# A change to a kernel

A Trainium2 kernel in raw Bass. Each change is traced through the code before it is run; then its result is given, and at the end why.

## The inputs

From the reference program:

~~~python
D_MODEL = 1024
BATCH = 1
SEQ = 1024
DEPTH = 1
D_MIX = D_MODEL
HY_WIDTH = D_MIX // 4
LRU_WIDTH = D_MIX // 4
MLA_HEADS = 8
MLA_V_DIM = (D_MIX - HY_WIDTH - LRU_WIDTH) // MLA_HEADS
MLA_NOPE_DIM = MLA_V_DIM
MLA_ROPE_DIM = MLA_V_DIM // 2
MLA_KV_LORA = 4 * MLA_V_DIM
MLA_Q_LORA = 12 * MLA_V_DIM
ROPE_THETA = 10000.0
Q_BLOCK = 128
HY_ORDER = 2
HY_SHORT_CONV = 3
HY_POS_EMB = 33
HY_FILTER_FFN = 64
HY_FAST_DECAY = 0.3
HY_SLOW_DECAY = 1.5
HY_DECAY_TARGET = 1e-2
LRU_BLOCKS = 4
LRU_BLOCK_WIDTH = LRU_WIDTH // LRU_BLOCKS
LRU_CONV = 4
LRU_C = 8.0
N_EXPERTS = 16
EC_CAPACITY_FACTOR = 2
EXPERT_FF = D_MODEL
EPS = 1e-5
IN_SIZES = [(HY_ORDER + 1) * HY_WIDTH, LRU_WIDTH, LRU_WIDTH, MLA_Q_LORA, MLA_KV_LORA, MLA_ROPE_DIM]
N_IN = sum(IN_SIZES)
IN_SPLITS = [int(v) for v in np.cumsum(IN_SIZES)[:-1]]
kernel_name = "hybrid_hyena_rglru_mla_ecmoe_encoder"
F32 = jnp.float32
~~~

The reference program's inputs, by name, type and shape:

~~~text
x: float32 [1, 1024, 1024]
ln_in_g: float32 [1024]
ln_in_b: float32 [1024]
w_in: float32 [1, 1024, 2336]
hy_conv_w: float32 [1, 3, 768]
hy_conv_b: float32 [1, 768]
hy_ffn_w1: float32 [1, 33, 64]
hy_ffn_b1: float32 [1, 64]
hy_sin_f1: float32 [1, 64]
hy_ffn_w2: float32 [1, 64, 64]
hy_ffn_b2: float32 [1, 64]
hy_sin_f2: float32 [1, 64]
hy_ffn_w3: float32 [1, 64, 1024]
hy_skip: float32 [1, 2, 256]
lru_conv_w: float32 [1, 4, 256]
lru_conv_b: float32 [1, 256]
lru_wa: float32 [1, 2, 4, 64, 64]
lru_ba: float32 [1, 2, 256]
lru_wx: float32 [1, 2, 4, 64, 64]
lru_bx: float32 [1, 2, 256]
lru_lambda: float32 [1, 2, 256]
mla_q_norm_g: float32 [1, 768]
mla_w_uq: float32 [1, 768, 768]
mla_kv_norm_g: float32 [1, 256]
mla_w_ukv: float32 [1, 256, 1024]
group_norm_g: float32 [1, 1024]
w_out: float32 [1, 1024, 1024]
ln_mix_g: float32 [1, 1024]
ln_mix_b: float32 [1, 1024]
router_w: float32 [1, 1024, 16]
exp_w_gate: float32 [1, 16, 1024, 1024]
exp_w_up: float32 [1, 16, 1024, 1024]
exp_w_down: float32 [1, 16, 1024, 1024]
ln_ffn_g: float32 [1, 1024]
ln_ffn_b: float32 [1, 1024]
~~~

## The kernel

This version passes the check below. Parts that the changes do not touch are left out, as marked.

~~~python
import numpy as np
import concourse.bass as bass
from concourse import mybir
from contextlib import ExitStack
F32 = mybir.dt.float32
F32R = mybir.dt.float32r
U32 = mybir.dt.uint32
ALU = mybir.AluOpType
ACT = mybir.ActivationFunctionType
AX = mybir.AxisListType
P = 128
D = 1024
T = 1024
KT = D // P
TT = T // P
HALF = 512
HYW = D // 4
LRW = D // 4
NH, DV, DR = 8, 64, 32
# ... lines 20 to 35 left out
C_GN, C_LG, C_LB, N_PAR = 54, 62, 70, 78
# ... lines 37 to 70 left out
def encoder(nc, A, out):
    ctx = ExitStack()
    with ctx:
# ... lines 74 to 106 left out
        par = mem(352, 80)
# ... lines 108 to 159 left out
        wq = mem(26576, 6, NH * DV)
        wqr = mem(29648, 6, NH * DR)
        wk, wv = mem(31184, 2, NH * DV), mem(32208, 2, NH * DV)
# ... lines 163 to 166 left out
        v_at = mem(9168, TT, NH * DV)
# ... lines 168 to 170 left out
        q_at = [mem(13264, NH // 2, T, p1=DQ), mem(976, NH // 2, T, p1=DQ)]
        k_at = [mem(19408, NH // 2, T, p1=DV), mem(33744, NH // 2, T, p1=DV)]
# ... lines 173 to 178 left out
        wout_in = mem(48080, 2, D)
        wout = [parts(at, D) for at in (19408, 21456, 976, 33744, 3024, 35792)] + [qs[0], ks[0]]
# ... lines 181 to 227 left out
        s_qkp = sem("head_split_pool")
        s_qk, s_nm, s_exp, s_tr = sem("scores_psum"), sem("neg_max"), sem("exp_done"), sem("max_turned")
        s_k1, s_max = sem("key_ones"), sem("rough_scores_psum")
        s_pa, s_sum, s_oi = sem("probs_added"), sem("prob_sums"), sem("sums_inverse")
        s_mr, s_pv, s_ot, s_ov = sem("max_row"), sem("pv_psum"), sem("o_copied"), sem("o_done")
        s_on = sem("o_scale")
# ... lines 234 to 236 left out
        s_wo, s_woh, s_wol = s_x[2:4], sem("w_out_high"), sem("w_out_split")
# ... lines 238 to 245 left out
        s_wc, s_wcu = [sem(f"expert_w_ld{c}") for c in range(WC)], sem("expert_w_used")
        s_ie, s_xe = sem("expert_idx"), [sem(f"xe_gathered{i}") for i in range(2)]
        s_xep, s_xea, s_xev = sem("xe_turned"), sem("xeT_act"), sem("xeT_dve")
        s_whi, s_wlo = sem("expert_w_high"), sem("expert_w_split")
        s_sil, s_hid = sem("silu_done"), sem("hidden_done")
        s_ht, s_hta, s_htv = sem("hid_turned"), sem("hidT_act"), sem("hidT_dve")
        s_yea, s_yev, s_sc = sem("ye_act"), sem("ye_dve"), sem("scattered")
        s_fx, s_out = s_wc[0:TT], sem("out_stored")
        s_xf = sem("final_psum")
        s_fg, s_fi, s_fn, s_fo = sem("final_gained"), sem("final_inverse"), sem("final_normed"), sem("final_done")
        s_dve, s_act, s_pool = sem("dve_chain"), sem("act_chain"), sem("pool_chain")
        def links(eng, chain):
            count = [0]
            def link(ins):
                count[0] += 1
                ins.then_inc(chain, 1)
                eng.wait_ge(chain, count[0])
            return link
        def tokens(ap):
            return ap.rearrange("(t p) d -> p t d", p=P)
        def rows(ap):
            return ap.rearrange("(k p) n -> p k n", p=P)
        def flat(ap3):
            return ap3.rearrange("p a b -> p (a b)")
        def reverse(m, a, b):
            return u_hy[:, m % 2, T - 1 - a:T - 1 - b:-1]
        w_in = rows(A["w_in"][0])
        x_tok, xh_tok, x1_tok, acc_tok = tokens(A["x"][0]), tokens(xhat_dram), tokens(x1_dram), tokens(acc_dram)
        out_tok = tokens(out[0])
        LR0, CQ0, KV0, KR0 = 3 * HYW, 3 * HYW + 2 * LRW, 3 * HYW + 2 * LRW + QL, 3 * HYW + 2 * LRW + QL + KVL
        PROJ = ([(P * m, P) for m in range(10)] + [(KV0 + P * m, P) for m in range(2)] + [(KR0, DR)]
                + [(CQ0 + P * m, P) for m in range(6)])
        N_HY, I_LR, I_LG, I_KV, I_KR, I_CQ = 6, 6, 8, 10, 12, 13
        CHUNKS = [(256 * c, 256) for c in range(5)] + [(KV0, 256), (KR0, DR)] + [(CQ0 + 256 * c, 256) for c in range(3)]
        LAST = [1, 3, 5, 7, 9, 11, 12, 14, 16, 18]
        def chunk_of(i):
            return min(c for c in range(len(CHUNKS)) if LAST[c] >= i)
        def proj_bank(i):
            return 2 * (i % 2) if i < N_HY else 6 if i < I_LG else 4 + 2 * (i % 2)
        def proj_before(i):
            return max([j for j in range(i) if proj_bank(j) == proj_bank(i)], default=None)
        def dve_reads(i):
            return sum(j not in (I_LG, I_LG + 1, I_KR) for j in range(i + 1))
        def act_read(i):
            if i in (I_KV, I_KV + 1):
                return s_sq, i - I_KV + 1
            return (s_sq, i - I_CQ + 3) if i >= I_CQ else (s_pja, min(i, I_KV) + 1)
        HEADS = [("key", i) for i in range(4)] + [("rope", 0), ("query", 0), ("rope", 1), ("query", 1), ("query", 2), ("query", 3)]
        U_HEAD0 = HEADS.index(("query", 0))
        N_UNIT = NH * TT
        SUMS = 10
# ... lines 297 to 308 stand in the diff
        def hy_bank(m):
            return 0 if m == N_HY - 1 else 4
        def spectra_bank(jt):
            return 0 if jt % 2 else 4
        def x1_count(i):
            return i + 1 + (i == TT - 1)
        def heads_bank(u):
            return 4 + 2 * (u % 2)
        def dve_heads(u):
            return sum(kind != "rope" for kind, _ in HEADS[:u + 1])
        block = ctx.enter_context(nc.Block())
        @block.sync
        def _(sp):
            sp.dma_start(mem(0, 256), A["c_tab"]).then_inc(s_tab, 16)
            for i in range(2):
                sp.dma_start(xr_in[:, i, :], x_tok[:, i, :]).then_inc(s_x[i], 16)
            for at, src in ((C_HYW, A["hy_conv_w"][0].rearrange("k (m p) -> (k m) p", p=P)),
                            (C_HYB, A["hy_conv_b"][0].rearrange("(m p) -> m p", p=P)),
                            (C_LRW, A["lru_conv_w"][0].rearrange("k (m p) -> (k m) p", p=P)),
                            (C_LRB, A["lru_conv_b"][0].rearrange("(m p) -> m p", p=P)),
                            (C_BA, A["lru_ba"][0].rearrange("k (m p) -> (k m) p", p=P)),
                            (C_BX, A["lru_bx"][0].rearrange("k (m p) -> (k m) p", p=P)),
                            (C_LAM, A["lru_lambda"][0].rearrange("k (m p) -> (k m) p", p=P)),
                            (C_QG, A["mla_q_norm_g"][0].rearrange("(m p) -> m p", p=P)),
                            (C_KVG, A["mla_kv_norm_g"][0].rearrange("(m p) -> m p", p=P)),
                            (C_GN, A["group_norm_g"][0].rearrange("(m p) -> m p", p=P)),
                            (C_LG, A["ln_in_g"].rearrange("(m p) -> m p", p=P)),
                            (C_LB, A["ln_in_b"].rearrange("(m p) -> m p", p=P))):
                sp.dma_start(prow[at:at + src.shape[0], :], src).then_inc(s_par, 16)
            for i, name in enumerate(("hy_ffn_b1", "hy_sin_f1", "hy_ffn_b2", "hy_sin_f2")):
                sp.dma_start(frow[i:i + 1, :], A[name]).then_inc(s_par, 16)
            def load_w(c):
                c0, w = CHUNKS[c]
                sp.dma_start(win_w[c][:, :, 0:w], w_in[:, :, c0:c0 + w]).then_inc(s_w[c % 3], 16)
            for i in range(2, 4):
                sp.dma_start(xr_in[:, i, :], x_tok[:, i, :]).then_inc(s_x[i], 16)
            load_w(0)
            for i in range(4, TT):
                sp.wait_ge(s_x[i % 4], 16)
                sp.dma_start(xr_in[:, i, :], x_tok[:, i, :]).then_inc(s_x[i % 4], 16)
            sp.wait_ge(s_tab, 16)
            for dst, src in ((pos_t, A["c_pos"]), (w1, A["hy_ffn_w1"][0]), (w2, A["hy_ffn_w2"][0]), (w3, A["hy_ffn_w3"][0])):
                sp.dma_start(dst, src).then_inc(s_tab, 16)
            load_w(1)
            sp.dma_start(win, rows(A["c_win"])).then_inc(s_tab, 16)
            load_w(2)
            for i in range(TT):
                sp.wait_ge(s_xn, i + 1)
                sp.dma_start(xh_tok[:, i, :], xr_in[:, i, :]).then_inc(s_xst, 16)
            sp.wait_ge(s_xst, 16 * TT)
            sp.wait_ge(s_xp, TT)
# ... lines 360 to 368 left out
            for part in range(2):
                g = slice(2, 8) if part else slice(0, 2)
# ... lines 371 to 389 left out
            for dst, name, n_k, d0 in ((wq, "mla_w_uq", 6, 0), (wqr, "mla_w_uq", 6, DV), (wk, "mla_w_ukv", 2, 0), (wv, "mla_w_ukv", 2, DV)):
                w = dst.shape[2] // NH
                for k in range(n_k):
                    src = A[name][0, P * k:P * k + P, :].rearrange("p (h n) -> p h n", h=NH)[:, :, d0:d0 + w]
                    sp.dma_start(dst[:, k, :].rearrange("p (h n) -> p h n", h=NH), src).then_inc(s_mw, 16)
# ... lines 395 to 401 left out
            for k in range(KT):
                if k >= 2:
                    sp.wait_ge(s_wol, k - 1)
                sp.dma_start(wout_in[:, k % 2, :], A["w_out"][0, P * k:P * k + P, :]).then_inc(s_wo[k % 2], 16)
            sp.wait_ge(s_sum, 4 * NH - 4)
# ... lines 407 to 410 left out
            sp.wait_ge(s_sum, 4 * NH - 1)
            sp.dma_start(xres[:, 0, :], xh_tok[:, 0, :]).then_inc(s_xh[0], 16)
            sp.wait_ge(s_sum, 4 * NH)
# ... lines 414 to 452 left out
                sp.wait_ge(s_fo, i + 1)
                sp.dma_start(out_tok[:, i, :], fin[:, i, :]).then_inc(s_out, 16)
            sp.wait_ge(s_out, 16 * TT)
        @block.gpsimd
        def _(pool):
            link = links(pool, s_pool)
            pool.memset(eps, EPS).then_inc(s_eps, 1)
            for nt in range(8):
                pool.wait_ge(s_hw, nt + 1)
                fwd, bwd = hw[:, nt % 2, 0:HALF], hw[:, nt % 2, HALF:]
                if nt == 0:
                    link(pool.memset(bwd[0:1, :], 0.0))
                pool.tensor_tensor(hf[:, nt, 0, :], fwd, bwd, ALU.add)
                pool.tensor_tensor(hf[:, nt, 1, :], fwd, bwd, ALU.subtract).then_inc(s_hab, 1)
            pool.wait_ge(s_z, 8)
            pool.memset(lruw, 0.0).then_inc(s_zero, 1)
            def add_squares(n, done):
                pool.wait_ge(s_sq, n + 1)
                pool.tensor_tensor(sqa, sqa, sq, ALU.add).then_inc(s_sqa, 1)
                pool.wait_ge(s_sqa, done)
            add_squares(1, 1)
            for n in range(3, 8):
                add_squares(n, n - 1)
            add_squares(9, 7)
            def head_low(h, part):
                pool.wait_ge(s_qkh, 2 * h + 3 + part)
                if part == 0:
                    _, lo, hi = qs[h % 2]
                    pool.tensor_tensor(lo[0:DQ, :], q_at[h // 4][:, h % 4, :], hi[0:DQ, :], ALU.subtract).then_inc(s_qkp, 1)
                else:
                    _, lo, hi = ks[h % 2]
                    pool.tensor_tensor(lo[0:DV, :], k_at[h // 4][:, h % 4, :], hi[0:DV, :], ALU.subtract).then_inc(s_qkp, 1)
            def add_pair(q):
                pool.wait_ge(s_exp, 2 * q + 2)
                if q >= 2:
                    pool.wait_ge(s_sum, q - 1)
                b = 2 * (q % 2)
                pool.tensor_tensor(p_pair[q % 2], p_at[:, b, :], p_at[:, b + 1, :], ALU.add).then_inc(s_pa, 1)
            for h in range(NH):
                if h == 0:
                    add_pair(0)
                    add_pair(1)
                    head_low(1, 0)
                    head_low(1, 1)
                for n in range(TT * h, TT * h + TT):
                    if n % 2 == 0 and n >= 4:
                        add_pair(n // 2)
                    if h and h + 1 < NH and n % TT in (1, 3):
                        head_low(h + 1, n % TT // 2)
                    if n in WOUT_AT:
                        k = WOUT_AT.index(n)
# ... lines 504 to 510 stand in the diff
                        g, c = divmod(m, 2)
                        pool.wait_ge(s_yh, m + 1)
                        pool.tensor_tensor(y_lo[g][:, c, :], (yT_hy, hs)[g][:, c, :], y_hi32[g][:, c, :], ALU.subtract).then_inc(s_yl, 1)
            def heads_out_low(i):
                pool.wait_ge(s_oh, i + 1)
                if i >= 2:
                    pool.wait_ge(s_mix, i - 1)
                pool.tensor_tensor(ya_lo[:, i % 2], yT_at[:, :, P * i:P * i + P], ya_hi32[:, i % 2], ALU.subtract).then_inc(s_ol, 1)
            def residual(i):
                res = xres[:, i % 2, :]
                pool.wait_ge(s_xh[i % 2], 32 + 16 * (i // 2 + 1))
                link(pool.tensor_tensor(res, res, gin, ALU.mult))
                pool.tensor_tensor(res, res, bin_, ALU.add).then_inc(s_res, 1)
            pool.wait_ge(s_gb, 32)
            residual(0)
            heads_out_low(0)
            heads_out_low(1)
            residual(1)
            for i in range(2, TT):
                residual(i)
                heads_out_low(i)
            def gather_first(e):
                pool.indirect_dma_start(xe[:, e, :], None, x1_dram,
                                        bass.IndirectOffsetOnAxis(ap=idx_t[:, e:e + 1], axis=0)).then_inc(s_xe[e], 16)
            def gather(e, n):
                copied, col = 2 * e + 2, slice(e, e + 1) if isinstance(e, int) else bass.ds(e, 1)
                pool.tensor_copy(idx_e[:, n:n + 1], idx_t[:, col]).then_inc(s_ie, 1)
                pool.tensor_copy(gate_e[:, n % 2:n % 2 + 1], gate_t[:, col]).then_inc(s_ie, 1)
                pool.wait_ge(s_ie, copied)
                if not isinstance(e, int):
                    pool.tensor_tensor(idle[:, 0:1], eps, eps, ALU.add)
                pool.indirect_dma_start(xe[:, n % 2, :], None, x1_dram,
                                        bass.IndirectOffsetOnAxis(ap=idx_e[:, n:n + 1], axis=0)).then_inc(s_xe[n % 2], 16)
            def finish(e, n, more):
                pool.wait_ge(s_yea, e + 1)
                pool.wait_ge(s_yev, e + 1)
                if more:
                    gather(e + 2, (n + 2) % 4)
                if not (isinstance(e, int) and e == 0):
                    pool.wait_ge(s_sc, 16 * e)
                if not isinstance(e, int):
                    pool.tensor_tensor(idle[:, 1:2], eps, eps, ALU.add)
                pool.indirect_dma_start(acc_dram, bass.IndirectOffsetOnAxis(ap=idx_e[:, n:n + 1], axis=0),
                                        ye[:, n % 2, :], None, compute_op=ALU.add).then_inc(s_sc, 16)
            for c in range(WS):
                _, lo, hi = wsplit[c]
                pool.wait_ge(s_whi, c + 1)
                pool.tensor_tensor(flat(lo), wraw[:, c], flat(hi), ALU.subtract).then_inc(s_wlo, 1)
            for i in range(2):
                pool.wait_ge(s_x1st[i], 16 * TT // 2)
                pool.wait_ge(s_acst[i], 16 * TT // 2)
# ... lines 562 to 578 left out
        def _(act):
            link = links(act, s_act)
            a = act.activation
            def sines(layer):
                for j in range(2):
                    act.wait_ge(s_arg, 2 * layer + j + 1)
                    h = slice(HALF * j, HALF * j + HALF)
# ... lines 586 to 589 left out
            def x_copy(p, k):
                if k == 0:
                    act.wait_ge(s_xp, 2 * p + 2)
                a(xT[:, k, 256 * p:256 * p + 256], bank(turn_bank(p) + k // 2)[:, 256 * (k % 2):256 * (k % 2) + 256], ACT.Identity,
                  scale=par[:, C_LG + k:C_LG + k + 1], bias=par[:, C_LB + k:C_LB + k + 1]).then_inc(s_xT, 1)
# ... lines 595 to 604 left out
            def hy_copy(m):
                act.wait_ge(s_ut, 2 * m + 1)
                a(g_hy[:, m // 2, :, 0, P * (m % 2):P * (m % 2) + P],
                  bank(hy_bank(m)).rearrange("p (i c) -> p i c", i=4), ACT.Copy).then_inc(s_uta, 1)
            def hy_centre(m):
# ... lines 610 to 613 left out
                for dst, src in ((u_hy[:, m % 2, 0:HALF], y[:, HALF:]), (reverse(m, 0, HALF), y[:, 0:HALF])):
                    ins = a(dst, src, ACT.Identity, scale=par[:, C_HYW + 6 + m:C_HYW + 7 + m], bias=par[:, C_HYB + m:C_HYB + m + 1])
# ... lines 616 to 630 left out
            for jt in range(4):
# ... lines 632 to 634 left out
                a(fodd[:, 0, :], bank(spectra_bank(jt) + 1), ACT.Copy).then_inc(s_fodd, 1)
                a(fodd[:, 1, :], bank(spectra_bank(jt) + 3), ACT.Copy).then_inc(s_fodd, 1)
            def odd_copies(o):
                for i in range(4):
# ... lines 639 to 641 left out
                    a(odd, bank(i)[:, HYW:], ACT.Copy).then_inc(s_od, 1)
            def lr_centre(c):
                act.wait_ge(s_pj, I_LR + c + 1)
                a(xr[:, c, :], bank(6, 2), ACT.Identity, scale=par[:, C_LRW + 4 + c:C_LRW + 5 + c],
                  bias=par[:, C_LRB + c:C_LRB + c + 1]).then_inc(s_pja, 1)
# ... lines 647 to 652 left out
            a(hsd, hss, ACT.Sqrt, scale=1.0 / HYW, bias=eps).then_inc(s_hsd, 1)
            link(a(spt[:, 0, :], par[:, C_LAM:C_LAM + 4], ACT.Abs))
            a(spt[:, 1, :], spt[:, 0, :], ACT.Exp, scale=-1.0).then_inc(s_spa, 1)
# ... lines 656 to 659 left out
            for c in range(2):
                act.wait_ge(s_hyT, c + 1)
                a(yT_hy[:, c, HALF:T], bank(2 * c), ACT.Copy)
                a(yT_hy[:, c, HALF - 1::-1], bank(2 * c + 1), ACT.Copy).then_inc(s_hyc, 1)
            def gates(q):
# ... lines 665 to 669 left out
                for j in range(2):
                    act.wait_ge(s_gmm, 2 * q + j + 1)
                    h = slice(HALF * j, HALF * j + HALF)
                    a(lx_[:, h], bank(1), ACT.Sigmoid, bias=par[:, C_BX + q:C_BX + q + 1])
                    a(lt_[:, h], bank(0), ACT.Sigmoid, bias=par[:, C_BA + q:C_BA + q + 1]).then_inc(s_gact, 1)
            def gate_rates(q):
                la_, lt_ = la[:, q % 2, :], lt[:, q % 2, :]
                act.wait_ge(s_gact, 2 * q + 2)
                a(la_, lt_, ACT.Exp, scale=nsp8[:, q:q + 1])
                a(lt_, lt_, ACT.Tanh, scale=sp8[:, q:q + 1]).then_inc(s_lact, 1)
# ... lines 680 to 688 left out
            def rms_root(dst, n, k):
                act.wait_ge(s_ssq, n)
                a(dst, bank(2, 2), ACT.Sqrt, scale=1.0 / k, bias=eps).then_inc(s_rsd, 1)
            def values_copy(t):
                act.wait_ge(s_vmm, t + 1)
                a(v_at[:, t, :], bank(t % 2), ACT.Copy).then_inc(s_va, 1)
# ... lines 695 to 707 left out
            a(kr[DV:P, :], bank(proj_bank(I_KR), 2, DV, P), ACT.Copy).then_inc(s_pja, 1)
# ... lines 709 to 723 left out
            def heads_copy(u):
# ... lines 725 to 733 left out
                a(dst, src, ACT.Copy, scale=1.0 if kind == "key" else SCALE).then_inc(s_hpa, 1)
            def head_high(h, part):
                if h >= 2:
                    act.wait_ge(s_qk, TT * (h - 1))
                if part == 0:
                    a(qs[h % 2][0][0:DQ, :], q_at[h // 4][:, h % 4, :], ACT.Copy).then_inc(s_qkh, 1)
                else:
                    a(ks[h % 2][0][0:DV, :], k_at[h // 4][:, h % 4, :], ACT.Copy).then_inc(s_qkh, 1)
            def rotary_high(slot):
                a(ks[slot][0][DV:DQ, :], kr[DV:DQ, :], ACT.Copy).then_inc(s_qkh, 1)
            def probs(n):
                h, kb = divmod(n, TT)
                act.wait_ge(s_qk, n + 1)
                if n >= 4:
                    act.wait_ge(s_pv, n - 3)
                    act.wait_ge(s_pa, n // 2 - 1)
                a(p_at[:, n % 4, :], bank(2 * (n % 2), 2), ACT.Exp).then_inc(s_exp, 1)
            def key_ones(slot):
                a(ks[slot][0][DQ:DR1, :].rearrange("p (a b) -> p a b", a=8), ones[DQ:DR1, :].unsqueeze(1).to_broadcast([TT, 8, 128]),
                  ACT.Copy).then_inc(s_k1, 1)
            def o_copy(h):
                act.wait_ge(s_pv, TT * (h + 1))
                if h >= 2:
                    act.wait_ge(s_ov, 2 * h - 2)
                a(o_raw[:, h % 2, :], bank(6), ACT.Copy).then_inc(s_ot, 1)
            for u in range(len(HEADS)):
                heads_copy(u)
                if u == U_HEAD0:
                    act.wait_ge(s_hpa, U_HEAD0 + 1)
                    act.wait_ge(s_hpv, dve_heads(U_HEAD0))
                    act.wait_ge(s_pj, len(PROJ))
                    act.wait_ge(s_qro, 1)
                    for step in (lambda: head_high(0, 0), lambda: head_high(0, 1), lambda: rotary_high(0), lambda: key_ones(0)):
                        step()
            act.wait_ge(s_hp, len(HEADS))
            act.wait_ge(s_hpa, len(HEADS))
            act.wait_ge(s_hpv, dve_heads(len(HEADS) - 1))
            act.wait_ge(s_qro, 2)
            for n in range(N_UNIT):
                h, kb = divmod(n, TT)
                if h and kb == 0:
                    o_copy(h - 1)
                probs(n)
                if n == 0:
                    rotary_high(1)
                if n == 1:
                    head_high(1, 0)
                if n == 2:
                    head_high(1, 1)
                    key_ones(1)
                if h + 2 < NH and kb == 7:
                    head_high(h + 2, 0)
                    head_high(h + 2, 1)
# ... lines 787 to 793 stand in the diff
                    act.wait_ge(s_qkp, 6)
                    act.wait_ge(s_rb, 3)
                    a(y_hi[g][:, c, :], (yT_hy, hs)[g][:, c, :], ACT.Copy).then_inc(s_yh, 1)
            o_copy(NH - 1)
            def heads_out(i):
                act.wait_ge(s_ov, N_OUT + i // 2 + 1)
                if i >= 2:
                    act.wait_ge(s_mix, i - 1)
                o = yT_at[:, :, P * i:P * i + P]
                a(ya_hi[:, i % 2], o, ACT.Copy).then_inc(s_oh, 1)
                a(o_sq[:, i % 2], o, ACT.Square).then_inc(s_sq, 1)
            def heads_root(i):
                act.wait_ge(s_ssq, ROWS + i + 1)
                a(asd[:, i:i + 1], bank(7)[:, i:i + 1], ACT.Sqrt, scale=1.0 / (NH * DV), bias=eps).then_inc(s_rsd, 1)
            heads_out(0)
            heads_out(1)
            def router_exp(i):
                act.wait_ge(s_rm, i + 1)
                a(aff[:, i % 4, 32 * (i // 4):32 * (i // 4) + NE], bank(6)[:, NE * (i % 2):NE * (i % 2) + NE], ACT.Exp, bias=rmx[:, i % 2:i % 2 + 1],
                  accum_out=rsm[:, i % 2:i % 2 + 1]).then_inc(s_re, 1)
            def x1_copy(i):
                act.wait_ge(s_x1p, 2 * i + 1)
                if i >= 2:
                    act.wait_ge(s_lg, i - 1)
                a(x1T[i % 2][:, 0:HALF], bank(4), ACT.Copy).then_inc(s_x1ta, 1)
            def mix_root(i):
                act.wait_ge(s_st, TT + i + 1)
                a(sd[:, i % 2:i % 2 + 1], mv[:, i % 2, 1:2], ACT.Sqrt, bias=eps).then_inc(s_sd, 1)
            def acc_start(i):
                act.wait_ge(s_x1, x1_count(i))
                if i >= 2:
                    act.wait_ge(s_acst[i % 2], 16 * (i // 2))
                a(accb[:, i % 2, :], x1t[:, i % 2, :], ACT.Copy, scale=ALPHA).then_inc(s_acc, 1)
                act.wait_ge(s_acc, i + 1)
                act.dma_start(acc_tok[:, i, :], accb[:, i % 2, :]).then_inc(s_acst[i % 2], 16)
            for i in range(TT):
                if i:
                    x1_copy(i - 1)
                heads_root(i)
                if i >= 2:
                    router_exp(i - 2)
                if i + 2 < TT:
                    heads_out(i + 2)
                mix_root(i)
                if i + 1 < TT:
                    acc_start(i)
            router_exp(TT - 2)
            x1_copy(TT - 1)
            router_exp(TT - 1)
            acc_start(TT - 1)
            def high(e, c):
# ... lines 845 to 847 left out
                a(flat(wsplit[c % WS][0]), wraw[:, c], ACT.Copy).then_inc(s_whi, 1)
            def turned(dst, b, bank_, event, n, done):
                act.wait_ge(event, n)
                a(flat(dst[0])[:, HALF * b:HALF * b + HALF], bank(bank_), ACT.Copy).then_inc(done, 1)
            def expert(e, slot, first, last):
                for c in range(WC):
# ... lines 854 to 863 left out
                    if c >= 10 and last:
                        act.wait_ge(s_wcu, WC * e + (c + 1))
                        cols = slice(HALF * (c - 10), HALF * (c - 10) + HALF)
                        a(yef[0][:, cols], bank(c - 4), ACT.Copy, scale=gate_e[:, slot:slot + 1]).then_inc(s_yea, 1)
                    elif c == 10:
# ... lines 869 to 871 left out
                        a(ye[:, slot, 0:HALF], bank(6), ACT.Copy, scale=gate_e[:, slot:slot + 1]).then_inc(s_yea, 1)
# ... lines 873 to 889 left out
            for i in range(TT):
# ... lines 891 to 894 left out
                a(fin[:, i, :], fin[:, i, :], ACT.Copy, scale=fin_rstd[:, i:i + 1]).then_inc(s_fn, 1)
        @block.tensor
        def _(pe):
# ... lines 898 to 1145 left out
            def rough(h, qt, b):
                q, k = qs[h % 2][0], ks[h % 2][0]
                for j in range(2):
                    ins = mm(bank(b + j), q[0:DQ, P * qt:P * qt + P], k[0:DQ, HALF * j:HALF * j + HALF], start=True, stop=True)
# ... lines 1150 to 1153 left out
            def rough_first(qt):
                if qt == 0:
                    pe.wait_ge(s_qkh, 3)
                if qt >= 2:
                    pe.wait_ge(s_nm, qt - 1)
                if qt == 3:
                    pe.wait_ge(s_qro, 2)
                rough(0, qt, 2 * (qt % 2))
            for u, (kind, i) in enumerate(HEADS):
# ... lines 1163 to 1193 left out
                for qt in ROUGH_AFTER.get(u, ()):
                    rough_first(qt)
            def rough_next(h, qt):
                if qt == 0:
                    pe.wait_ge(s_qkh, 2 * h + 4)
                    pe.wait_ge(s_mr, h)
                pe.wait_ge(s_nm, TT * h + qt)
                rough(h, qt, 4)
            def scores(n):
# ... lines 1203 to 1209 left out
                elif kb == 0:
                    pe.wait_ge(s_k1, 2)
                    pe.wait_ge(s_qkl, 4)
                    pe.wait_ge(s_qkp, 2 * h)
                    pe.wait_ge(s_mr, h + 1)
                if n >= 2:
                    pe.wait_ge(s_exp, n - 1)
                q, k = qs[h % 2], ks[h % 2]
                kc = slice(P * kb, P * kb + P)
                for j in range(2):
                    out_, qc = bank(2 * (n % 2) + j), slice(HALF * j, HALF * j + HALF)
                    mm(out_, k[0][0:DR1, kc], q[0][0:DR1, qc], start=True, stop=False)
                    mm(out_, k[0][0:DQ, kc], q[1][0:DQ, qc], start=False, stop=False)
                    ins = mm(out_, k[1][0:DQ, kc], q[0][0:DQ, qc], start=False, stop=True)
                ins.then_inc(s_qk, 1)
            def pv(n):
                h, kb = divmod(n, TT)
                pe.wait_ge(s_exp, n + 1)
                if h and kb == 0:
                    pe.wait_ge(s_ot, h)
                for j in range(2):
                    ins = mm(bank(6, 1, DV * j, DV * j + DV), v_at[:, kb, DV * h:DV * h + DV], p_at[:, n % 4, HALF * j:HALF * j + HALF],
                             start=(kb == 0), stop=(kb == TT - 1))
                ins.then_inc(s_pv, 1)
            def sum_pair(q):
                h, m = divmod(q, 4)
                pe.wait_ge(s_pa, q + 1)
                if h and m == 0:
                    pe.wait_ge(s_ov, 2 * h)
                for j in range(2):
                    ins = mm(bank(7, 1, DV * j, DV * j + DV), ones[:, 0:DV], p_pair[q % 2][:, HALF * j:HALF * j + HALF],
                             start=(m == 0), stop=(m == 3))
                ins.then_inc(s_sum, 1)
            scores(0)
            pe.wait_ge(s_hpa, len(HEADS))
            pe.wait_ge(s_hpv, dve_heads(len(HEADS) - 1))
            scores(1)
            for h in range(NH):
                more = h + 1 < NH
                for m in range(4):
                    n = TT * h + 2 * m
                    slots = (ROUGH_AT if h else ROUGH_AT_0) if more else {}
                    if m < 3:
                        for i in range(2):
                            scores(n + 2 + i)
                            for qt in slots.get((m, i), ()):
                                rough_next(h + 1, qt)
                        if m == 0 and h:
                            sum_pair(4 * h - 1)
                    elif more:
                        max_turn(h + 1)
# ... lines 1261 to 1271 stand in the diff
                    scores(TT * h + TT + 1)
            sum_pair(4 * NH - 1)
            def x1_turn(i):
                for b in range(2):
                    pe.wait_ge(s_x1, i + 1 if b == 0 else x1_count(i))
                    if i:
                        pe.wait_ge((s_x1ta, s_x1tv)[b], i)
                    for k in range(4):
                        ins = pe.transpose(bank(4 + b)[:, P * k:P * k + P], x1t[:, i % 2, HALF * b + P * k:HALF * b + P * k + P], ident)
                    ins.then_inc(s_x1p, 1)
            def logits(i):
                if i == 0:
                    pe.wait_ge(s_rw, 48 + 16)
                else:
                    pe.wait_ge(s_re, i)
                pe.wait_ge(s_x1ta, i + 1)
                for k in range(KT):
                    if k == KT // 2:
                        pe.wait_ge(s_x1tv, i + 1)
                    ins = mm(bank(6)[:, NE * (i % 2):NE * (i % 2) + NE], x1T[i % 2][:, P * k:P * k + P], rw[:, k, :], start=(k == 0), stop=(k == KT - 1))
                ins.then_inc(s_lg, 1)
            pe.wait_ge(s_wol, KT)
            pe.wait_ge(s_yl, 4)
            def mix_half(b0, j, k, high, low, first, last):
                out_, cols = bank(b0 + j), slice(HALF * j, HALF * j + HALF)
                mm(out_, high, wout[k][0][:, cols], start=first, stop=False)
                mm(out_, high, wout[k][1][:, cols], start=False, stop=False)
                return mm(out_, low, wout[k][0][:, cols], start=False, stop=last)
            def mix(b0, k, high, low, first, last):
                mix_half(b0, 0, k, high, low, first, last)
                return mix_half(b0, 1, k, high, low, first, last)
            for i in range(TT):
                if i:
                    pe.wait_ge(s_mxau, i)
                for k in range(4):
                    ins = mix(0, k, y_hi[k // 2][:, k % 2, P * i:P * i + P], y_lo[k // 2][:, k % 2, P * i:P * i + P], k == 0, k == 3)
                ins.then_inc(s_mxa, 1)
                if i:
                    x1_turn(i - 1)
                pe.wait_ge(s_sq, SUMS + i + 1)
                if i == 0:
                    pe.wait_ge(s_ov, N_OUT + 4)
                else:
                    pe.wait_ge(s_rsd, ROOTS + i)
                for c in range(4):
                    ins = mm(bank(7)[:, i:i + 1], o_sq[:, i % 2, c, :], ones[:, 0:1], start=(c == 0), stop=(c == 3))
                ins.then_inc(s_ssq, 1)
                pe.wait_ge(s_ol, i + 1)
                if i:
                    pe.wait_ge(s_mixu, i)
                if i + 1 < TT:
# ... lines 1323 to 1402 left out
            for i in range(TT):
# ... lines 1404 to 1410 left out
                for j in range(2):
                    pe.wait_ge(s_yev, NE + j)
                    out_, pick_i, cols = bank(2 * (i % 4) + j), picks[:, P * i:P * i + P], slice(HALF * j, HALF * j + HALF)
                    mm(out_, pick_i, yef[0][:, cols], start=False, stop=False)
                    ins = mm(out_, pick_i, yef[1][:, cols], start=False, stop=True)
                ins.then_inc(s_xf, 1)
        @block.vector
        def _(v):
# ... lines 1419 to 1450 left out
            v.tensor_copy(par[:, 0:N_PAR], bank(0)[:, 0:N_PAR]).then_inc(s_parc, 1)
# ... lines 1452 to 1468 left out
            def hy_taps(m):
                v.wait_ge(s_pja, m + 1)
                u, y = u_hy[:, m % 2, :], bank(proj_bank(m), 2)
                w0, w2 = par[:, C_HYW + m:C_HYW + m + 1], par[:, C_HYW + 12 + m:C_HYW + 13 + m]
# ... lines 1473 to 1517 left out
            def lr_taps(c):
                v.wait_ge(s_pja, I_LR + c + 1)
                x, y = xr[:, c, :], bank(6, 2)
                w = [par[:, C_LRW + 2 * k + c:C_LRW + 2 * k + c + 1] for k in range(4)]
# ... lines 1522 to 1578 left out
            link(ts(r_, par[:, C_LAM:C_LAM + 4], -1.0, 0.0, ALU.mult, ALU.max))
# ... lines 1580 to 1604 left out
            latent(I_KV, ckv[:, 0, :], par[:, C_KVG:C_KVG + 1])
            scan(1)
            latent(I_KV + 1, ckv[:, 1, :], par[:, C_KVG + 1:C_KVG + 2])
# ... lines 1608 to 1619 left out
            latent(I_CQ, cq[:, 0, :], par[:, C_QG:C_QG + 1])
            scan(3)
            for c in range(1, 6):
                latent(I_CQ + c, cq[:, c, :], par[:, C_QG + c:C_QG + c + 1])
# ... lines 1624 to 1631 left out
                v.wait_ge(s_hp, u + 1)
                ts(at[0:DV, (2 * i + 1) % 4, :], bank(heads_bank(u), 2, DV, P), 1.0 if kind == "key" else SCALE, None, ALU.mult).then_inc(s_hpv, 1)
            def rope(i):
                v.wait_ge(s_krm, 2 + i)
                tt(rtmp, bank(2, 2), sin_t, ALU.mult)
                link(tt(qrope, qrope, cos_t, ALU.mult))
                for h in range(4):
                    rows_ = slice(DR * h, DR * h + DR)
                    ins = tt(q_at[i][DV:DQ, h, :], qrope[rows_, :], rtmp[rows_, :], ALU.add)
                ins.then_inc(s_qro, 1)
            def head_low(h, part):
                v.wait_ge(s_qkh, 1 + part)
                if part == 0:
                    _, lo, hi = qs[h % 2]
                    tt(lo[0:DQ, :], q_at[h // 4][:, h % 4, :], hi[0:DQ, :], ALU.subtract).then_inc(s_qkl, 1)
                else:
                    _, lo, hi = ks[h % 2]
                    tt(lo[0:DV, :], k_at[h // 4][:, h % 4, :], hi[0:DV, :], ALU.subtract).then_inc(s_qkl, 1)
            def row_max(h, qt, b):
                v.wait_ge(s_max, TT * h + qt + 1)
                v.tensor_reduce(nm[:, h % 2, qt:qt + 1], bank(b, 2), AX.X, ALU.max, negate=True).then_inc(s_nm, 1)
            def max_rows(h):
                v.wait_ge(s_tr, h + 1)
                m8, eye = bank(0 if h == 0 else 4)[0:TT, 0:P], ident[0:TT, 0:TT]
                tt(qs[h % 2][0][DQ:DR1, :].rearrange("p (a b) -> p a b", a=TT), m8.unsqueeze(1).to_broadcast([TT, TT, P]),
                   eye.unsqueeze(2).to_broadcast([TT, TT, P]), ALU.mult).then_inc(s_mr, 1)
            def rotary_low(slot):
                v.wait_ge(s_qkh, 3 + slot)
                _, lo, hi = ks[slot]
                tt(lo[DV:DQ, :], kr[DV:DQ, :], hi[DV:DQ, :], ALU.subtract).then_inc(s_qkl, 1)
            for u, (kind, i) in enumerate(HEADS):
                if kind != "rope":
                    heads_copy(u)
                if u == U_HEAD0 + 2:
                    row_max(0, 2, 0)
                if u and HEADS[u - 1][0] == "rope":
                    rope(HEADS[u - 1][1])
                if u == U_HEAD0 - 1:
                    v.wait_ge(s_rsd, 3)
                    link(v.reciprocal(rb_lru, rb_lru))
                    for c in range(2):
                        ins = tt(hs[:, c, :], hs[:, c, :], rb_lru, ALU.mult)
                    ins.then_inc(s_rb, 1)
                if u == U_HEAD0 + 1:
                    head_low(0, 0)
                    head_low(0, 1)
                    rotary_low(0)
                for qt in ROUGH_AFTER.get(u, ()):
                    row_max(0, qt, 2 * (qt % 2))
                if u == len(HEADS) - 2:
                    for qt in ROUGH_WITHIN.values():
# ... lines 1683 to 1695 stand in the diff
            for h in range(NH):
                more = h + 1 < NH
                slots = (ROUGH_AT if h else ROUGH_AT_0) if more else {}
# ... lines 1699 to 1718 stand in the diff
                b = i % 2
                v.wait_ge(s_lg, i + 1)
                v.tensor_reduce(rmx[:, b:b + 1], bank(6)[:, NE * b:NE * b + NE], AX.X, ALU.max, negate=True).then_inc(s_rm, 1)
            def router_share(i):
                b = i % 2
                v.wait_ge(s_re, i + 1)
                link(v.reciprocal(rri[:, b:b + 1], rsm[:, b:b + 1]))
                e_ = aff[:, i % 4, 32 * (i // 4):32 * (i // 4) + NE]
                ts(e_, e_, rri[:, b:b + 1], None, ALU.mult).then_inc(s_aff, 1)
            def x1_copy(i):
                v.wait_ge(s_x1p, 2 * i + 2)
                if i >= 2:
                    v.wait_ge(s_lg, i - 1)
                v.tensor_copy(x1T[i % 2][:, HALF:], bank(5)).then_inc(s_x1tv, 1)
            link(v.memset(aff, 0.0))
            for i in range(TT):
                b = i % 2
                x = x1t[:, b, :]
                v.wait_ge(s_mxa, i + 1)
                v.wait_ge(s_res, i + 1)
                if i >= 2:
                    v.wait_ge(s_x1st[b], 16 * (i // 2))
                    v.wait_ge(s_acc, i - 1)
                    v.wait_ge(s_x1p, 2 * (i - 1))
                stt(x, xres[:, b, :], ALPHA, bank(0, 2), ALU.mult, ALU.add).then_inc(s_mxau, 1)
                if i:
                    x1_copy(i - 1)
                if i >= 2:
                    router_max(i - 2)
                v.wait_ge(s_rsd, ROOTS + i + 1)
                v.reciprocal(ars[:, i:i + 1], asd[:, i:i + 1]).then_inc(s_on, 1)
                if i >= 2:
                    router_share(i - 2)
                v.wait_ge(s_on, i + 1)
                v.wait_ge(s_mxau, i + 1)
                if i + 1 < TT:
                    v.wait_ge(s_mix, i + 1)
                    stt(x, bank(2, 2), ars[:, i:i + 1], x, ALU.mult, ALU.add).then_inc(s_mixu, 1)
                    v.wait_ge(s_mixu, i + 1)
                    stats(x, st[:, b, :], mv[:, b, :]).then_inc(s_st, 1)
                    v.wait_ge(s_sd, TT + i + 1)
                    v.wait_ge(s_gb, 64)
                    link(v.reciprocal(rstd[:, b:b + 1], sd[:, b:b + 1]))
                    link(stt(x, x, mv[:, b, 0:1], gmix, ALU.subtract, ALU.mult))
                    stt(x, x, rstd[:, b:b + 1], bmix, ALU.mult, ALU.add).then_inc(s_x1, 1)
            halves = [slice(0, HALF), slice(HALF, D)]
            for j, h in enumerate(halves):
                v.wait_ge(s_mix, TT + j)
                ins = stt(x[:, h], bank(2 + j), ars[:, TT - 1:TT], x[:, h], ALU.mult, ALU.add)
                if j == 0:
                    link(ins)
# ... lines 1770 to 1814 left out
            def turned(dst, b, bank_, high_done, n, done):
                v.wait_ge(high_done, n)
                h = slice(HALF * b, HALF * b + HALF)
                tt(flat(dst[1])[:, h], bank(bank_), flat(dst[2])[:, h], ALU.subtract).then_inc(done, 1)
            def expert(e, slot, first, last):
                for c in range(WC):
# ... lines 1821 to 1836 left out
                    if c >= 10 and last:
                        v.wait_ge(s_yea, NE - 1 + c - 9)
                        cols = slice(HALF * (c - 10), HALF * (c - 10) + HALF)
                        stt(yef[1][:, cols], bank(c - 4), gate_e[:, slot:slot + 1], yef[2][:, cols], ALU.mult, ALU.subtract).then_inc(s_yev, 1)
# ... lines 1841 to 1882 left out
~~~

## The check

Each version is built for the chip and then run in the instruction-level simulator with its race detector on. The run must end, and the outputs must be finite and agree with the reference within bounds. A version can fail by a data race, a semaphore race, a deadlock, NaN or inf, wrong values, a read of memory that it has not written, or a refusal by the build. The simulator fills memory that was never written with NaN and refuses most reads of bytes that still belong to an earlier tile. The race detector takes semaphore waits and drains, with what follows from them, as order. Queue order serves between TensorE's matmuls and transposes, except in the row-tile case below; on another engine it does not order a compute instruction's write after an earlier compute instruction's read, whatever the distance. It also counts as data races, when nothing orders them, two engines on one PSUM bank and 32-partition quadrant, reads included; two matmuls from different row tiles of one tiling mode into one bank and quadrant; and two Pool instructions in which different Q7 cores both read or both write the same 16 partitions, the cores being counted from each operand's start partition. A wait on an engine's compute instruction covers its earlier compute instructions. Most reads of SBUF or PSUM bytes last written under another tensor's name are refused, padding included.

## Change 1, to the kernel above

~~~diff
--- before.py
+++ after.py
@@ -297,12 +297,12 @@
         ROWS = 3
         ROOTS = 3
         N_OUT = 2 * (NH - 1)
-        WOUT_AT = [TT * h + qt for h, qt in ((3, 2), (3, 5), (5, 2), (5, 5), (6, 2), (6, 5), (7, 2), (7, 5))]
-        GROUPS_AT = [TT * h + qt for h, qt in ((2, 5), (2, 6), (4, 5), (4, 6))]
+        WOUT_AT = [TT * h + qt for h, qt in ((3, 2), (3, 3), (5, 2), (5, 3), (6, 2), (6, 3), (7, 2), (7, 3))]
+        GROUPS_AT = [TT * h + qt for h, qt in ((2, 6), (2, 7), (4, 2), (4, 3))]
         ROUGH_AFTER = {U_HEAD0 + 1: (0, 1), U_HEAD0 + 3: (3, 4)}
         ROUGH_WITHIN = {(U_HEAD0 + 4, 0): 5, (U_HEAD0 + 4, 1): 6, (U_HEAD0 + 4, 2): 7}
         ROUGH_AT = {(0, 0): (0,), (0, 1): (1,), (0, 2): (2,), (1, 0): (3,), (1, 1): (4,), (1, 2): (5,), (2, 0): (6,), (2, 1): (7,)}
-        ROUGH_AT_0 = {(0, 2): (0,), (1, 0): (1,), (1, 1): (2,), (1, 2): (3, 4), (2, 0): (5,), (2, 1): (6,), (2, 2): (7,)}
+        ROUGH_AT_0 = {(0, 2): (0,), (1, 0): (1,), (1, 1): (2,), (1, 2): (3,), (2, 0): (4,), (2, 1): (5,), (2, 2): (6,), (2, 3): (7,)}
         DR1 = DQ + TT
         def turn_bank(pair):
             return 0 if pair == 1 else 4
@@ -504,7 +504,7 @@
                         _, lo, hi = wout[k]
                         pool.wait_ge(s_woh, k + 1)
                         w = wout_in[:, k % 2, :]
-                        link(pool.tensor_scalar(w, w, par[:, C_GN + k:C_GN + k + 1], None, ALU.mult))
+                        pool.wait_ge(s_qkp, min(2 * h + 1 + (n % TT >= 3), 2 * NH - 2))
                         pool.tensor_tensor(lo, w, hi, ALU.subtract).then_inc(s_wol, 1)
                     if n in GROUPS_AT:
                         m = GROUPS_AT.index(n)
@@ -787,7 +787,9 @@
                 if n in WOUT_AT:
                     k = WOUT_AT.index(n)
                     act.wait_ge(s_wo[k % 2], 32 + 16 * (k // 2 + 1))
-                    a(wout[k][0], wout_in[:, k % 2, :], ACT.Copy, scale=par[:, C_GN + k:C_GN + k + 1]).then_inc(s_woh, 1)
+                    w = wout_in[:, k % 2, :]
+                    link(a(w, w, ACT.Copy, scale=par[:, C_GN + k:C_GN + k + 1]))
+                    a(wout[k][0], w, ACT.Copy).then_inc(s_woh, 1)
                 if n in GROUPS_AT:
                     m = GROUPS_AT.index(n)
                     g, c = divmod(m, 2)
@@ -1261,11 +1263,13 @@
                     if m == 2:
                         sum_pair(4 * h)
                         sum_pair(4 * h + 1)
+                        for qt in slots.get((2, 2), ()):
+                            rough_next(h + 1, qt)
                     if m == 3:
                         sum_pair(4 * h + 2)
                     pv(n)
                     pv(n + 1)
-                    for qt in slots.get((m, 2), ()):
+                    for qt in slots.get((m, 2 if m < 2 else 3), ()):
                         rough_next(h + 1, qt)
                 if more:
                     scores(TT * h + TT)
@@ -1683,13 +1687,13 @@
                         row_max(0, qt, 2 * (qt % 2))
                     max_rows(0)
             def sums_inverse(h, c):
-                cols = slice(256 * c, 256 * c + 256)
+                cols = slice(P * c, P * c + P)
                 if c == 0:
                     v.wait_ge(s_sum, 4 * h + 4)
                 v.reciprocal(bank(7)[:, cols], bank(7)[:, cols]).then_inc(s_oi, 1)
             def o_scale(h, j, c0, c1):
                 v.wait_ge(s_ot, h + 1)
-                v.wait_ge(s_oi, 2 * h + (c1 + 255) // 256)
+                v.wait_ge(s_oi, 4 * h + c1 // P)
                 half = slice(DV * j, DV * j + DV)
                 tt(yT_at[DV * (h % 2):DV * (h % 2) + DV, h // 2, HALF * j + c0:HALF * j + c1], o_raw[half, h % 2, c0:c1],
                    bank(7, 1, DV * j, DV * j + DV)[:, c0:c1], ALU.mult).then_inc(s_ov, 1)
@@ -1699,20 +1703,27 @@
                 if h == 0:
                     rotary_low(1)
                 for m in range(3):
-                    for i in range(3):
+                    for i in range(4):
                         for qt in slots.get((m, i), ()):
                             row_max(h + 1, qt, 4)
                         if h and (m, i) == (0, 1):
                             sums_inverse(h - 1, 0)
+                            sums_inverse(h - 1, 1)
                         if h and (m, i) == (0, 2):
-                            sums_inverse(h - 1, 1)
-                        if h and m == 1 and i < 2:
-                            o_scale(h - 1, i, 0, HALF)
+                            sums_inverse(h - 1, 2)
+                        if h and (m, i) == (1, 0):
+                            sums_inverse(h - 1, 3)
+                        if h and (m, i) == (1, 1):
+                            o_scale(h - 1, 0, 0, HALF)
+                        if h and (m, i) == (1, 2):
+                            o_scale(h - 1, 1, 0, HALF)
                 if more:
                     max_rows(h + 1)
             sums_inverse(NH - 1, 0)
+            sums_inverse(NH - 1, 1)
             o_scale(NH - 1, 0, 0, 256)
-            sums_inverse(NH - 1, 1)
+            sums_inverse(NH - 1, 2)
+            sums_inverse(NH - 1, 3)
             for j, c in ((0, 1), (1, 0), (1, 1)):
                 o_scale(NH - 1, j, 256 * c, 256 * c + 256)
             def router_max(i):
~~~

### Trace

**Step 1. Hunks in order.**
- Tables: `WOUT_AT` moves offset 5 to 3. `GROUPS_AT` becomes units 22, 23, 34, 35. `ROUGH_AT_0` spreads query tiles 3 to 7 and uses key (2,3).
- Pool: the linked in-place `tensor_scalar` on `wout_in` is replaced by a wait on `s_qkp`.
- ACT: it now scales `wout_in` in place under `link`, then copies into `wout[k][0]`.
- PE: slot (2,2) moves before the pv pair of m=2, and slot (2,3) goes after it.
- DVE: `sums_inverse` has four 128-column pieces in bank 7, with `s_oi` four per head. The `range(4)` loop and tail are re-ordered.

**Step 2. Can the new `s_qkp` wait be met?**
Before the loop, `head_low(1,0)` and `(1,1)` bring the count to 2. In head h (1 to 6), offset 1 brings 2h+1 and offset 3 brings 2h+2.
- Unit 26 (h=3, offset 2) waits for 7, which offset 1 issued.
- Unit 27 waits for 8, and `head_low(4,1)` stands above the WOUT block of the same trip.
- Units 50 and 51 wait for 13 and 14.
- Units 58 and 59 take the min, 14, and head 7 adds none.

Every target is the number already issued by Pool itself, so no wait is out of reach.

**Step 3. Does that wait cover what the removed link covered?**
Pool's queue does not order a write after an earlier read. The buffers overlap: `wout[0..1]` at 19408 and 21456 lie on `k_at[0]`, `wout[2]`/`wout[4]` at 976 and 3024 on `q_at[1]`, and `wout[3]`/`wout[5]` at 33744 and 35792 on `k_at[1]`. The definition of `parts` is left out; the spacing of 2048 fits a high half followed by a low half of 1024 words.
- k=4, unit 50: the low half from 4048 is q of head 7, read by Pool's `head_low(7,0)`, increment 13. The wait is 13.
- k=5, unit 51: the low half from 36816 is k of head 7, read by `head_low(7,1)`, increment 14. The wait is 14. Offset 3 is the earliest unit at which this read has been issued, and the term `(n % TT >= 3)` covers it.
- k=2, 3: heads 4 and 5 end at increment 10; the waits are 11 and 12.
- k=6, 7: `qs[0]`, `ks[0]` lows were last written by Pool for head 6 (11, 12); the wait is 14.

**Step 4. Are ACT's writes into those buffers ordered after the other engines?**
`probs(n)` waits `s_qk` n+1, and `scores` at kb=0 waits `s_qkp` 2h. At unit 26 that gives 6, all of heads 1 to 3. At units 42 and 43 it gives 10. At 50 and 51 it gives 12, and the high halves there, 3024 and 35792, belong to head 6 (increments 11, 12). ACT's own earlier reads in `head_high` reach it back through `s_qkh`, PE and `s_qk`. At unit 58, `s_qk` 59 covers every PE read of head 6 in slot 0. Pool's write of the lows follows `s_woh`, so it inherits the same order. ACT's reads of head 7 precede Pool's lows through the `s_qkh` waits in `head_low`.

**Step 5. Is the in-place scaling safe?**
`act.wait_ge(s_wo[k % 2], ...)` admits the row block. `link(a(w, w, ...))` makes ACT wait for the scaling before the copy reads it. `s_woh` is on the copy, after the scaling, so Pool sees the scaled `w` and the high half. The low is still scaled weight minus rounded weight. The reload of the slot waits for `s_wol` k-1, the subtract of block k-2, and that follows ACT's accesses by `s_woh`. Operands are SBUF with a per-partition scale, a form ACT used before. Removing Pool's link merely shortens its own count.

**Step 6. Can loads and the earlier units lock up?**
Block 3 at unit 43 needs `s_wol` 2, given at Pool unit 27. Block 5 at 51 needs 4, given at 43; block 7 at 59 needs 6, given at 51. At Pool unit 26, `add_pair(13)` needs `s_exp` 28 and `s_sum` 12. ACT reaches exp 28 without a later Pool event: `probs(27)` needs `s_pa` 12, from `add_pair(11)`. SP's lines 395 to 401 are left out; blocks 0 and 1 are issued back to back after them.

**Step 7. The group units.**
ACT at 22 waits `s_qkp` 6, given by Pool at unit 19, which needs only `s_exp` 20 and `s_sum` 8. Pool at 22 first does `add_pair(11)`, needing exp 24, i.e. `probs(23)`, which follows ACT's unit-22 copy without waiting on it; then `s_yh` 1 is met. At 34 and 35 the wait of 6 is long met. The placement of `y_hi` and `y_lo` is left out, so what else those bytes hold is not judged; the guarding waits are unchanged.

**Step 8. Do PE's slots and DVE's loop agree?**
For h=0, PE issues tiles 0 to 7 at (0,2), (1,0), (1,1), (1,2), (2,0), (2,1), (2,2), (2,3). The key `2 if m < 2 else 3` gives (2,3) after `pv(5)`, and (3,3) is absent. DVE's `range(4)` reaches the same keys in the same order. `rough_next` waits `s_nm` for TT*h+qt, so banks 4 and 5 are rewritten after the reduce. For h≥1 the eight keys occur once on each side. Tile 7 precedes `max_turn(h+1)` in m=3.

**Step 9. Bank 7 and `s_oi`.**
Do the thresholds cover every piece? In head h, DVE inverts pieces 0, 1 at (0,1), 2 at (0,2), 3 at (1,0): counts 4(h-1)+1 to 4(h-1)+4. `o_scale(h-1, j, 0, HALF)` waits 4(h-1)+4. In the tail, (0,256) waits 28+2, after two pieces; the 512 ends wait 32. Pieces cover 4×128=512 columns.

PE's first rewrite, `sum_pair(4h)`, waits `s_ov` 2h, both scalings of the previous head. The scale's `(c1 + 255)` expression is gone and no printed old-count wait remains.

**Step 10. A cycle through the later scalings?**
The scalings stand after `row_max` of tiles 4 and 5. PE issues tile 5 in m=1, and `sum_pair(4h)` only in m=2 after tile 7. Tile 6 needs the maximum of tile 5, which precedes the second scaling; tile 7 needs tile 6's maximum, after it. The scalings need `s_ot` h, given by ACT at unit 8h from `s_pv` 8h, and `s_sum` 4h from m=0. Pool's `add_pair(4h+1)` needs `s_sum` 4h, already there, and `add_pair(4h+2)` needs 4h+1, given in m=2. `probs(8h+5)` needs `s_pa` 4h+1 only, so `scores(8h+7)` runs before that sum. No cycle closes. `o_copy(h)` needs `s_ov` 2h-2, head h-2's scalings; `s_ov` still totals 14+4, as `heads_out` expects.

**Step 11. Weighing.**
No printed line gives a fault. The riskiest new access is Pool's low write of block 5 at unit 51 onto the key rows of head 7, which Pool itself has just read. It is closed by `pool.wait_ge(s_qkp, min(2 * h + 1 + (n % TT >= 3), 2 * NH - 2))`, which is 14 there. The residual risk sits in hidden placements at the moved group units. The forecast is a pass.

Verdict before the run: it passes the check (chance of passing: 86 in 100).

### Result

The version passed the check. It also gave the right result on a Trainium2 chip.

## Why change 1 passed

A near version failed with a data race:

~~~text
RaceCondition: Single-core race (core 0)
WRITE(split_at_3024_1024_58) without proper synchronization with prior op READ(arena_49) which is Pool instruction #77, but this WRITE is only synchronized with Pool instructions through #75.
Prior Instruction I-536 :  PL TensorTensor wait:S[head_high]>=17 out=[dt.float32r@split_at_39888_1024_51_set+1024:[[2048, 96], [1, 1024]]] in=[dt.float32@arena_49_set+4048:[[53200, 96], [1, 1024]], dt.float32@split_at_39888_1024_51_set:[[2048, 96], [1, 1024]]] op=AluOpType.subtract  update:S[head_split_pool]++1
[cut]
~~~

From that version to this one:

~~~diff
--- before.py
+++ after.py
@@ -505,4 +505,5 @@
                         pool.wait_ge(s_woh, k + 1)
                         w = wout_in[:, k % 2, :]
+                        pool.wait_ge(s_qkp, min(2 * h + 1 + (n % TT >= 3), 2 * NH - 2))
                         pool.tensor_tensor(lo, w, hi, ALU.subtract).then_inc(s_wol, 1)
                     if n in GROUPS_AT:
~~~

The easiest place to break was Pool's low half of `wout[4]`, `wout[5]`, which lies on head 7's query and key rows that `head_low` reads on Pool itself. The check states that on Pool queue order does not order a write after an earlier read. The old `link(pool.tensor_scalar(...))` stood between the two and made Pool wait for its own chain; this change removes it.

The added `pool.wait_ge(s_qkp, min(2 * h + 1 + (n % TT >= 3), 2 * NH - 2))` does that work. At unit 50 (h=6) it waits for 13, the increment of `head_low(7, 0)`; at unit 51 for 14, that of `head_low(7, 1)`.

The near version differs in that line alone. Its message names the prior read at `arena_49_set+4048`, with `wait:S[head_high]>=17`: `2 * h + 3 + part` gives h=7, part 0. The write to `split_at_3024_1024_58` is `wout[4]`, Pool's low at unit 50: the message puts a low half 1024 words past the start of its split, and 3024 + 1024 is 4048. It was synchronized only through #75, not #77. The other paths are too old: `probs(50)` rests on `scores` of head 6, which waited `s_qkp` 12, and it waits `s_pa` 24, from `add_pair(23)`, which stands two Pool instructions before that read.

The trace in hindsight. The forecast was right. Step 3 decided it: it asked what the removed link covered and matched 13 and 14 to the reads of head 7. Step 11 named block 5; the near run failed on block 4, closed by the same line.

Step 5 is false in "merely shortens its own count": the link also held earlier Pool reads, as the near run shows.
Step 7 is false in "needs only `s_exp` 20 and `s_sum` 8": `head_low(3, 1)` also waits `s_qkh` 10, given by ACT at unit 15.
Step 10 is false in "needs `s_pa` 4h+1 only": `probs(8h+5)` also waits `s_qk` 8h+6 and `s_pv` 8h+2, both reachable.

Step 3 guessed the layout of `parts`; the message's +4048 read fits it. Step 7's unseen `y_hi` and `y_lo` places raised no fault.

To carry over. When a linked instruction is removed from a Pool stream, check which earlier Pool reads its wait also covered, and that a new wait counts up to the last read of the bytes written next.
